# A change to a kernel

A Trainium2 kernel in raw Bass. Each change is traced through the code before it is run; then its result is given, and at the end why.

## The inputs

From the reference program:

~~~python
D_MODEL = 2048
BATCH = 1
SEQ = 256
DEPTH = 1
MIX_WIDTH = D_MODEL
POOL_WIDTH = MIX_WIDTH // 2
POOL_WINDOWS = (2, 4, 8, 16)
POOL_GROUP = POOL_WIDTH // len(POOL_WINDOWS)
ATTN_WIDTH = MIX_WIDTH - POOL_WIDTH
HEAD_DIM = 128
N_HEADS = ATTN_WIDTH // HEAD_DIM
DILATED_PATTERNS = ((128, 1), (512, 4), (2048, 16))
MAX_WINDOW = max(w for w, _ in DILATED_PATTERNS)
Q_BLOCK = 128
IN_WIDTH = POOL_WIDTH + 3 * ATTN_WIDTH
D_FF = 4 * D_MODEL
NORM_EPS = 1e-6
N_MEM = 256
D_MIX = D_MODEL
D_DELTA = D_MIX // 2
D_CONV = D_MIX - D_DELTA
DN_HEADS = 8
DN_HEAD_DIM = D_DELTA // DN_HEADS
DN_CONV_W = 4
DN_CHUNK = 64
CF_CONV_W = 31
XA_HEADS = 4
XA_HEAD_DIM = D_MODEL // XA_HEADS
D_FF_2 = 4 * D_MODEL
EPS = 1e-6
D_IN = 4 * D_DELTA + 2 * DN_HEADS + 2 * D_CONV
_drawn_inputs = setup_inputs
def setup_inputs(seed=0):
    out = dict(first_inputs(seed))
    for name, value in second_inputs(seed + 1).items():
        if name != "x":
            out[name + "_2"] = value
    return out
def setup_inputs(seed=0):
    import zlib
    import numpy as np
    out = dict(_drawn_inputs(seed))
    spreads = {}
    factors = {'norm_mix_g_2': 3.596,
     'dn_norm_g_2': 8.0,
     'cf_dw_b_2': 3.221,
     'cf_ln_g_2': 20.3,
     'cf_ln_b_2': 23.556,
     'norm_xa_g_2': 8.0,
     'norm_mem_g_2': 8.0,
     'norm_mlp_g_2': 12.62,
     'norm_final_g_2': 22.649}
    for name, (base, spread) in spreads.items():
        noise = np.random.default_rng([zlib.crc32(name.encode()), seed]).standard_normal(out[name].shape)
        drawn = base * np.exp(spread * noise) if base else spread * noise
        out[name] = __import__('jax').numpy.asarray(drawn.astype(out[name].dtype))
    for name, factor in factors.items():
        out[name] = (out[name] * factor).astype(out[name].dtype)
    return out
~~~

## The kernel

This version passes the check below. Parts that the changes do not touch are left out, as marked.

~~~python
from contextlib import ExitStack
import numpy as np
import concourse.bass as bass
from concourse import mybir
F32 = mybir.dt.float32
F32R = mybir.dt.float32r
ACT = mybir.ActivationFunctionType
ALU = mybir.AluOpType
AX_X = mybir.AxisListType.X
P = 128
T = 256
TT = T // P
# ... lines 13 to 18 left out
COLS = 1024
BANK = 512
STEP = 2
# ... lines 22 to 24 left out
SIDE = 32
HEADS = 8
HD = 128
CHUNK = 64
# ... lines 29 to 34 left out
XHD = D // XHEADS
# ... lines 36 to 38 left out
LEVELS = 6
# ... lines 40 to 42 left out
    same = (i[:, None] // CHUNK) == (i[None, :] // CHUNK)
# ... lines 44 to 68 left out
class Own:
    def __init__(self, eng, sem):
        self.eng, self.sem, self.n = eng, sem, 0
    def mark(self, ins):
        self.n += 1
        ins.then_inc(self.sem, 1)
    def wait(self):
        self.eng.wait_ge(self.sem, self.n)
def build(nc, x, mem, vectors, squares, alibi, pool_avg, w_in, pool_w, pool_scale, w_out, w_up, w_down,
          final_g, w_in2, a_log, dt_bias, w_out2, wq, wk, wv, wo, w1, w2, final_g2, out):
    ctx = ExitStack()
    with ctx:
# ... lines 81 to 85 left out
        def at(name, shape, where, dtype=F32):
# ... lines 87 to 93 left out
        SQ = at("squares", [P, 11, P], 112)
# ... lines 95 to 103 left out
        IDENT, TRI, SAME, NEGMASK, ONES = (SQ[:, n, :] for n in range(5))
# ... lines 105 to 170 left out
        LT = units_at("lower_t", 5)
        ATT = units_at("attn_t", 4)
        XT = units_at("inverse_t", 3)
        PAIRS = HEADS
        XP = at("inverse", [P, PAIRS, P], slot(0))
        XM = at("inverse_half", [P, PAIRS, P], slot(0) + 4)
        WL = at("level_product", [P, PAIRS, P], slot(7))
        XN = at("inverse_half_t", [P, PAIRS, P], slot(7) + 4)
        OFF_DIAGONAL = at("level_masks", [P, LEVELS - 2, P], slot(10) + 4)
# ... lines 180 to 224 left out
        ps = ctx.enter_context(nc.psum_tensor("ps", [P, 8, BANK], F32))
# ... lines 226 to 330 left out
        w_done = sem("w_done")
        wl_ready = sem("wl_ready")
        xw_done = sem("xw_done")
        inv_done = sem("inv_done")
        inv_a = sem("inv_a")
# ... lines 336 to 445 left out
        def move(eng, name, tokens, landed, before):
# ... lines 447 to 458 left out
            for i in tokens:
                for g in range(P // SIDE):
                    if name in ("bq", "bv"):
                        eng.dma_start(rs[g * SIDE:(g + 1) * SIDE, i].rearrange("p t h c -> p (t h c)"),
                                      rt[i * SIDE:(i + 1) * SIDE, g].rearrange("p t h c -> p (t h c)")).then_inc(landed, 16)
                    else:
                        eng.dma_start(rs[g * SIDE:(g + 1) * SIDE, :, i].rearrange("p t m r -> p t (m r)"),
                                      rt[i * SIDE:(i + 1) * SIDE, :, g * T:(g + 1) * T]).then_inc(landed, 16)
# ... lines 467 to 483 left out
            k = CONV * QK_TILES + n * HEADS + c
            return VEC[:, 1, k:k + 1]
        def dw_tap(j, c):
            k = j * HEADS + c
# ... lines 488 to 493 stand in the diff
            sp.dma_start(SQ[:, 0, :], squares[:, 0, :]).then_inc(gains_landed, 16)
            sp.dma_start(VEC_RAW[:, 0, :], vectors[0]).then_inc(gains_landed, 16)
            def load(s, src):
                if s >= NRAW:
# ... lines 498 to 504 left out
            def load_x(n, first, end):
                cols = slice(first * P, end * P)
                sp.dma_start(X[:, :, cols], x.rearrange("(t p) d -> p t d", p=P)[:, :, cols]).then_inc(x_landed[n], 16)
            def load_mlp(m, s0, p_m, h, up, down):
                rows = down.rearrange("(h s j p) n -> h s p j n", h=2, j=STEP, p=P)
                for half in range(2):
# ... lines 511 to 519 left out
                    for d in range(2):
                        for k in range(HK // STEP):
                            load(h0 + 4 * PS + d * (HK // STEP) + k, rows[half, k, :, :, d * COLS:(d + 1) * COLS])
# ... lines 523 to 552 left out
            sp.dma_start(OFF_DIAGONAL[:], squares[:, 11:, :]).then_inc(sq_landed, 16)
# ... lines 554 to 575 left out
        def _(pool):
# ... lines 577 to 585 left out
            def root(n, width, power=None, times=None):
                cols = slice(TT * n, TT * n + TT)
                power = halves[:, 0:TT] if power is None else power
                pool.wait_ge(sq_done, TT * (n + 1))
                own.mark(pool.tensor_scalar(ms[:, cols], ss[:, cols], 1.0 / width, EPS, ALU.mult, ALU.add))
                own.wait()
                pool.wait_ge(halves_ready, 2)
                last = pool.tensor_tensor(rstd[:, cols], ms[:, cols], power, ALU.pow)
                if times is not None:
                    own.mark(last)
                    own.wait()
                    last = pool.tensor_tensor(rstd[:, cols], rstd[:, cols], rstd[:, TT * times:TT * times + TT], ALU.mult)
# ... lines 598 to 666 left out
            for t in range(TT):
                col = slice(TT * N_F2 + t, TT * N_F2 + t + 1)
                part = ss_part[:, t:t + 1]
# ... lines 670 to 678 left out
        def _(pe):
            def gains_turn():
                pe.wait_ge(gains_landed, 32)
                pe.transpose(ps[:, 0, 0:P], VEC_RAW[:, 0, :], IDENT).then_inc(vec_turned, 1)
# ... lines 683 to 835 left out
            def turn_rows(src, group, done):
                for c in range(HEADS):
                    for t in range(TT):
                        last = pe.transpose(ps[:, 4 * group + c // 2, (c % 2) * T + t * P:(c % 2) * T + (t + 1) * P], src(c, t), IDENT)
# ... lines 840 to 845 left out
            def turn_probs(h):
# ... lines 847 to 850 left out
                pe.transpose(ps[:, 2 + s, 0:P], S1[:, s, 0:P], IDENT)
                pe.transpose(ps[:, 2 + s, P:T], S1[:, s, P:T], IDENT)
                pe.transpose(ps[:, 2 + s, T:NS], S1[:, s, T:NS], IDENT).then_inc(probs_turned, 1)
# ... lines 854 to 904 left out
            gemm_pass(S_OUT, P_OUT, during_out_a, H_OUT)
            gemm_pass(S_OUT + PS, P_OUT + 1)
            mlp(0, S_MLP, P_MLP, H_MLP)
            def turn_back(src, group, done):
                for t in range(TT):
# ... lines 910 to 918 stand in the diff
                    stationary(H_IN2)
                    pe.wait_ge(ba_split, 2)
                    for f in range(KT):
                        if f:
                            pe.matmul(ps[0:NBA, 4, 0:T], BAW[:, f, 0:NBA], HLO[:, f, :], start=False, stop=False)
# ... lines 924 to 927 left out
                elif (k, j) == (PS - 1, 0):
                    pe.wait_ge(ba_columns, 1)
                    for t in range(TT):
                        last = pe.transpose(ps[:, 5, 2 * t * NBA:2 * (t + 1) * NBA], BAT[0:2 * NBA, t * P:(t + 1) * P], IDENT[0:2 * NBA, 0:2 * NBA])
# ... lines 932 to 945 left out
            def during_v(k, j):
                if (k, j) == (2, 0):
                    left(P_IN2 + 1)
                    pe.transpose(ps[0:U16, 4, 0:P], gcs[:].rearrange("p t h -> p (t h)"), IDENT).then_inc(rows_ready, 1)
            def during_z(k, j):
                if (k, j) == (1, 0):
                    left(P_IN2 + 2)
                    pe.wait_ge(silu_ready, 2)
                    turn_back(COUT, 0, conv_back)
            def during_ga(k, j):
# ... lines 956 to 962 stand in the diff
                if k == 2:
                    left(P_IN2 + 3)
                    pe.wait_ge(qn_ready, 1)
                    turn_rows(lambda h, t: QTOK[:, t, h * HD:(h + 1) * HD], 1, qk2_turned)
                elif k == 3:
# ... lines 968 to 982 left out
                        t, h = u // HEADS, u % HEADS
                        last = pe.matmul(ps[:, 4 + u // 4, (u % 4) * P:(u % 4 + 1) * P],
                                         KT2[:, h, t * P:(t + 1) * P], with_[:, h, t * P:(t + 1) * P], start=True, stop=True)
                    last.then_inc(gram_done, 1)
            def during_gb(k, j):
# ... lines 988 to 1003 stand in the diff
                if k == 4:
                    pe.wait_ge(ht_lo, KT * (H_MEM + 1))
                    pe.wait_ge(v_ready, 1)
                    for u in range(U16):
                        t, h = u // HEADS, u % HEADS
                        last = pe.matmul(ps[:, 4 + u // 4, (u % 4) * P:(u % 4 + 1) * P], XT[:, u, :], VTOK[:, t, h * HD:(h + 1) * HD], start=True, stop=True)
                    last.then_inc(uw_done, 1)
                elif k == 5:
                    pe.wait_ge(uw_ready, 1)
                    pe.wait_ge(kbg_ready, 1)
                    for h in range(HEADS):
                        for t in range(TT):
                            last = pe.matmul(ps[:, 4 + h // 2, (h % 2) * T + t * P:(h % 2) * T + (t + 1) * P],
                                             KBG[:, t, h, :], XT[:, t * HEADS + h, :], start=True, stop=True)
                    last.then_inc(uw_done, 1)
            def during_wk1(k, j):
# ... lines 1020 to 1023 left out
                rows = slice(r, r + CHUNK)
                if k == 0:
                    return
                if k % 2 == 0:
# ... lines 1028 to 1031 left out
                    other = slice(CHUNK - r, P - r)
                    for h in range(HEADS):
                        tokens = slice(t * P + r, t * P + r + CHUNK)
                        pe.matmul(ps[rows, 4 + h // 4, (h % 4) * P:(h % 4 + 1) * P], WT[:, h, tokens], ST[:, h, :], start=True, stop=True)
                        last = pe.matmul(ps[other, 6 + h // 4, (h % 4) * P:(h % 4 + 1) * P], QT2[:, h, tokens], ST[:, h, :], start=True, stop=True)
                    last.then_inc(ws_done, 1)
                else:
# ... lines 1039 to 1044 left out
                    if n + 1 < T // CHUNK:
                        for h in range(HEADS):
                            last = pe.matmul(ps[:, 4 + h // 4, (h % 4) * P:(h % 4 + 1) * P], KTOK[rows, t, h * HD:(h + 1) * HD], U[rows, t, h, :], start=True, stop=True)
# ... lines 1048 to 1087 left out
            pe.wait_ge(inv_a, 2)
# ... lines 1089 to 1162 left out
        def _(act):
            own = Own(act, act_own)
            def split_next(s):
# ... lines 1166 to 1171 left out
                act.activation(WHI[:, s % NSPLIT], RAW[:, s % NRAW], ACT.Copy).then_inc(hi_ready, 1)
# ... lines 1173 to 1177 left out
            def split_tiles(h, g, first, end, group):
                for k in range(first, end):
                    act.wait_ge(turned, TURNED[h] + k // 2 + 1)
                    v = ps[:, 4 * group + (k % 8) // 2, (k % 2) * T:(k % 2 + 1) * T]
                    if g is None:
                        act.activation(HHI[:, k, :], v, ACT.Copy).then_inc(ht_hi, 1)
                    else:
                        act.activation(HHI[:, k, :], v, ACT.Copy, scale=gain(g(k))).then_inc(ht_hi, 1)
            def split_blocks(h, g0, half):
                wait_landed(act, (h, half))
                for m in range(KT // 2):
                    k = KT // 2 * half + m
                    act.activation(HHI[:, k, :].rearrange("p (j r) -> p j r", r=SIDE),
                                   blocks_of((h, half))[1][:, :, :, m, :].rearrange("p t i r -> p (t i) r"), ACT.Copy, scale=gain(g0 + k)).then_inc(ht_hi, 1)
            def left(s_end, p, t, dst, func=ACT.Copy, norm=None):
# ... lines 1193 to 1197 left out
                scale = 1.0
                if norm is not None:
                    act.wait_ge(rstd_ready, norm + 1)
                    scale = rstd_of(norm, t)
                act.activation(dst, ps[:, g:g + 2, :].rearrange("p b n -> p (b n)"), func, scale=scale).then_inc((out0, out1)[t], 1)
# ... lines 1203 to 1205 left out
            def mlp(m, s_m, p_m, norm, h, g_of):
                for half in range(2):
                    s0, p0, q0 = s_m + half * HALF_STEPS, p_m + half * HALF_PASSES, 8 * m + 4 * half
                    def hidden_hi(p):
                        act.wait_ge(hidden_squared, q0 + p + 1)
                        for t in range(TT):
                            act.activation(AHI[:, 8 * p:8 * p + 8, t * P:(t + 1) * P].rearrange("p m (i r) -> p m i r", r=SIDE),
                                           RS[:, t].rearrange("p i m r -> p m i r"), ACT.Copy).then_inc(at_hi, 1)
# ... lines 1214 to 1235 left out
            def turned_probs(h):
# ... lines 1237 to 1240 left out
                act.activation(PT1[:, s, :], ps[:, 2 + s, 0:NS], ACT.Copy).then_inc(pt_ready, 1)
# ... lines 1242 to 1247 left out
            act.activation(WHI[:, 0, 0], RAW[:, 0, 0], ACT.Copy).then_inc(first_hi, 1)
            act.wait_ge(raw_landed[0], 16)
            act.activation(WHI[:, 0, 1], RAW[:, 0, 1], ACT.Copy).then_inc(hi_ready, 1)
            split_tiles(H_IN, lambda k: G_IN + k, STEP, 2 * STEP, 1)
            for n in range(4):
                for k in range(PS):
# ... lines 1254 to 1264 left out
                    elif n in (1, 2) and k == 5:
                        wait_landed(act, ("aq", "ak")[n - 1])
                        act.activation((QT, KTT)[n - 1][:].rearrange("p h (j r) -> p h j r", r=SIDE),
                                       RS_U[:].rearrange("p t i m r -> p m (t i) r"), ACT.Copy).then_inc((qt_ready, kt_ready)[n - 1], 1)
# ... lines 1269 to 1283 left out
            for n in range(2):
                for k in range(PS):
                    if n > 0 or k >= AHEAD:
                        split_next(S_OUT + n * PS + k)
                    if (n, k) == (0, 2):
                        act.wait_ge(pooled, 1)
                        act.activation(DT[:].rearrange("p h t -> p (h t)"), ps[:, 4:8, :].rearrange("p b n -> p (b n)"), ACT.Copy).then_inc(pooled_ready, 1)
# ... lines 1291 to 1302 left out
            act.activation(BAW[:, :, 0:NBA], BARAW[:], ACT.Copy).then_inc(ba_split, 1)
            flat_low = ps[:, 0:4, :].rearrange("p b n -> p (b n)")
            flat_high = ps[:, 4:8, :].rearrange("p b n -> p (b n)")
            def conv_load(n):
# ... lines 1307 to 1310 left out
                act.activation(CIN[:, :, CONV - 1:].rearrange("p c (j r) -> p c j r", r=SIDE), RS[:].rearrange("p t i m r -> p m (t i) r"), ACT.Copy).then_inc(cin_ready, 1)
# ... lines 1312 to 1314 left out
            def back_store(n, dst):
                wait_landed(act, ("bq", None, "bv")[n])
                act.activation(dst[:, 0, :].rearrange("p (h i c) -> p h i c", h=HEADS, c=SIDE),
                               (RS_BQ, None, RS_BV)[n][:, :, 0].rearrange("p i h c -> p h i c"), ACT.Copy).then_inc(sec0, 1)
            def conv_store(dst, group):
                act.wait_ge(conv_back, 1)
                act.activation(dst[:, 0, :], ps[:, 4 * group:4 * group + 2, :].rearrange("p b n -> p (b n)"), ACT.Copy).then_inc(sec0, 1)
# ... lines 1322 to 1337 left out
            for k in range(PS):
# ... lines 1339 to 1341 left out
                elif k == 1:
# ... lines 1343 to 1347 left out
                    act.activation(sp_e[:], sp_e[:], ACT.Exp, scale=-1.0).then_inc(spe_ready, 1)
                elif k == 3:
                    conv_load(0)
                elif k == 5:
                    act.wait_ge(gate_summed, 1)
                    act.activation(egl[:].rearrange("p (t b) h -> p b t h", b=2), ps[:, 0:2, 32:48].rearrange("p b (t h) -> p b t h", h=HEADS), ACT.Exp)
                    act.activation(gcs[:].rearrange("p t h -> p (t h)"), ps[:, 0, 0:U16], ACT.Copy).then_inc(gcs_ready, 1)
# ... lines 1355 to 1361 left out
            for k in range(PS):
# ... lines 1363 to 1367 left out
                elif k in (4, 5):
                    if k == 4:
                        act.wait_ge(rows_ready, 1)
                        act.activation(GROWS[0:U16, :], ps[0:U16, 4, 0:P], ACT.Copy).then_inc(diag_ready, 1)
# ... lines 1372 to 1390 left out
            for k in range(PS):
# ... lines 1392 to 1395 left out
                if k in (2, 3, 4):
                    act.wait_ge(qk2_turned, k - 1)
                    dst = (QT2, KT2, KBT)[k - 2]
                    act.activation(dst[:].rearrange("p h t -> p (h t)"), flat_high, ACT.Copy).then_inc(qk2_ready, 1)
# ... lines 1400 to 1403 left out
                    act.activation(DEC[:], DEC[:], ACT.Exp).then_inc(decay_ready, 1)
            for k in range(PS):
                split_next(S_IN2 + 5 * PS + k)
                if k == 0:
                    left(S_IN2 + 5 * PS, P_IN2 + 4, 0, GA[:, 0, :], norm=N_IN2)
# ... lines 1409 to 1415 stand in the diff
                        rows, cols = slice(r, r + SIDE), slice(r + SIDE, r + CHUNK)
                        last = act.activation(XT[rows, 0:PAIRS, cols], ps[rows, 4:6, :].rearrange("p b (u c) -> p (b u) c", c=P)[:, :, cols],
                                              ACT.Copy, scale=-1.0)
                    last.then_inc(inv_a, 1)
            for k in range(PS):
                split_next(S_KV + k)
                if k == 0:
                    left(S_KV, P_IN2 + 5, 0, GBT[:, 0, :], ACT.Sigmoid, N_IN2)
                    split_turned(H_MEM, lambda k: G_MEM + k, 0, 1)
                    left(S_KV, P_IN2 + 5, 1, GBT[:, 1, :], ACT.Sigmoid, N_IN2)
                elif k == 2:
                    split_turned(H_MEM, lambda k: G_MEM + k, 1, 1)
                elif k == 3:
                    wait_landed(act, "gl")
                    act.wait_ge(pad31_ready, 1)
                    act.activation(CIN31[:, :, DW - 1:].rearrange("p c (j r) -> p c j r", r=SIDE), RS_U[:].rearrange("p t i m r -> p m (t i) r"), ACT.Copy).then_inc(c31_in, 1)
                    act.wait_ge(c31_in, 1)
                    act.wait_ge(bke_ready, 1)
                    for t in range(TT):
                        for h in range(HEADS):
                            last = act.activation(KBG[:, t, h, :], KTOK[:, t, h * HD:(h + 1) * HD], ACT.Copy, scale=bke[:, t, h:h + 1])
                    last.then_inc(kbg_ready, 1)
                elif k == 4:
                    act.wait_ge(uw_done, 1)
                    act.activation(U[:].rearrange("p t h d -> p (t h d)"), flat_high, ACT.Copy).then_inc(uw_ready, 1)
                elif k == 5:
                    act.wait_ge(uw_done, 2)
                    act.activation(WT[:].rearrange("p h t -> p (h t)"), flat_high, ACT.Copy).then_inc(uw_ready, 1)
                elif k == 6:
                    act.wait_ge(kbg_ready, 1)
                    act.wait_ge(exps_ready, 1)
                    for t in range(TT):
                        for h in range(HEADS):
                            v = KTOK[:, t, h * HD:(h + 1) * HD]
                            last = act.activation(v, v, ACT.Copy, scale=kd[:, t, h:h + 1])
                    last.then_inc(kdec_ready, 1)
            for k in range(PS):
# ... lines 1453 to 1456 left out
                if k == 1:
                    act.wait_ge(state_done, 1)
                    act.activation(ST[:], ps[:, 4:6, :].rearrange("p b (h d) -> p (b h) d", d=HD), ACT.Copy).then_inc(state_ready, 1)
                elif k == 3:
                    act.wait_ge(attn_done, 1)
                    act.activation(O[0:CHUNK, 0], ps[0:CHUNK, 6:8, :].rearrange("p b (h d) -> p (b h) d", d=HD), ACT.Copy).then_inc(qs_ready, 1)
                elif k % 2 == 0 and k:
                    n = k // 2
                    t, rows = n // 2, slice(CHUNK * (n % 2), CHUNK * (n % 2) + CHUNK)
                    other = slice(CHUNK - rows.start, P - rows.start)
                    act.wait_ge(ws_done, n)
                    act.activation(O[rows, t], ps[other, 6:8, :].rearrange("p b (h d) -> p (b h) d", d=HD), ACT.Copy).then_inc(qs_ready, 1)
            for k in range(PS):
# ... lines 1470 to 1482 left out
                if k in (5, 6):
                    t = k - 5
                    for h in range(HEADS):
                        u = t * HEADS + h
                        last = act.activation(O[:, t, h, :], O[:, t, h, :], ACT.Copy, scale=orst[:, u:u + 1])
# ... lines 1488 to 1495 left out
            for k in range(PS):
# ... lines 1497 to 1503 left out
                elif k in (3, 4):
                    act.wait_ge(c_final, k - 2)
                    for c in range(4 * k - 12, 4 * k - 8):
                        act.activation(CS[:, c, :], COUT31[:, c, :], ACT.Silu, scale=dw_vec(1, c), bias=dw_vec(2, c)).then_inc(cs_ready, 1)
                        act.wait_ge(cs_ready, c + 1)
                        act.activation(HHI[:, HEADS + c, :], CS[:, c, :], ACT.Copy).then_inc(ht_hi, 1)
            for k in range(PS):
                split_next(S_OUT2 + PS + k)
                if k in (1, 3):
                    n = (k - 1) // 2
                    wait_landed(act, ("xk0", "xk1")[n])
                    act.activation(KXT[:, 8 * n:8 * n + 8, :].rearrange("p h (j r) -> p h j r", r=SIDE),
                                   (RS_XQ, RS_U)[n][:].rearrange("p t i m r -> p m (t i) r"), ACT.Copy).then_inc(kx_ready, 1)
                elif k == 6:
                    split_blocks(H_XQ, G_XQ, 0)
            def xprobs_of(h, b0):
# ... lines 1520 to 1523 left out
                for q in range(TT):
                    last = act.activation(PX[:, s, q, :], ps[:, b0 + s, q * T:(q + 1) * T], ACT.Exp, bias=nmax[:, s, q:q + 1],
                                          scale=float(XHD) ** -0.5, accum_out=den[:, h, q:q + 1])
                last.then_inc(xprobs, 1)
            def xturned_probs(h, b0):
# ... lines 1529 to 1532 left out
                act.activation(PXT[:, s].rearrange("p k t -> p (k t)"), ps[:, b0 + 2 + s, :], ACT.Copy).then_inc(xpt, 1)
            for n in range(2):
                for k in range(PS):
# ... lines 1536 to 1543 left out
                    elif (n, k) == (1, 2):
                        act.wait_ge(kx_turned, 1)
                        act.activation(QXT[:, 0:8, :].rearrange("p k t -> p (k t)"), flat_high, ACT.Copy).then_inc(kx_ready, 1)
# ... lines 1547 to 1556 left out
            act.activation(QXT[:, 8:16, :].rearrange("p k t -> p (k t)"), flat_low, ACT.Copy).then_inc(kx_ready, 1)
# ... lines 1558 to 1577 left out
            def scale_early(t, c):
# ... lines 1579 to 1581 left out
                act.activation(v, v, ACT.Copy, scale=rstd_of(N_F2, t)).then_inc(early_final, 1)
# ... lines 1583 to 1593 left out
        def _(dve):
            own = Own(dve, dve_own)
            def split_next(s):
# ... lines 1597 to 1600 left out
                dve.tensor_tensor(WLO[:, s % NRAW], RAW[:, s % NRAW], WHI[:, s % NSPLIT].bitcast(F32), ALU.subtract).then_inc(lo_ready, 1)
            def split_turned(h, g, half, group):
                split_tiles(h, g, KT // 2 * half, KT // 2 * (half + 1), group)
            def split_tiles(h, g, first, end, group):
                for k in range(first, end):
                    dve.wait_ge(ht_hi, KT * h + k // 2 * 2 + 2)
                    v = ps[:, 4 * group + (k % 8) // 2, (k % 2) * T:(k % 2 + 1) * T]
                    if g is None:
                        dve.tensor_tensor(HLO[:, k, :], v, HHI[:, k, :].bitcast(F32), ALU.subtract).then_inc(ht_lo, 1)
                    else:
                        dve.scalar_tensor_tensor(HLO[:, k, :], v, gain(g(k)), HHI[:, k, :].bitcast(F32), ALU.mult, ALU.subtract).then_inc(ht_lo, 1)
            def turn(name, rows, p):
                if name in RT_AFTER:
                    wait_landed(dve, RT_AFTER[name])
                for t, o in enumerate((out0, out1)):
                    dve.wait_ge(o, p + 1)
                    dve.transpose(blocks_of(name)[0][:, t, :].rearrange("p (g m r) -> p g m r", g=P // SIDE, r=SIDE),
                                  rows[:, t, :].rearrange("p (m g r) -> p g m r", g=P // SIDE, r=SIDE)).then_inc(blocks_turned, 1)
            def turn_residual(h, half):
                turn((h, half), X[:, :, COLS * half:COLS * (half + 1)], X_PASS[h] + half)
            def turn_conv(name, n):
# ... lines 1622 to 1624 left out
                for t in range(TT):
                    dve.transpose(blocks_of(name)[0][:, :, t],
                                  COUT[:, :, t * P:(t + 1) * P].rearrange("p h (j r) -> p j h r", r=SIDE)).then_inc(blocks_turned, 1)
            def split_blocks(h, g0, half):
                for m in range(KT // 2):
                    k = KT // 2 * half + m
                    dve.wait_ge(ht_hi, KT * h + k // 2 * 2 + 2)
                    dve.scalar_tensor_tensor(HLO[:, k, :].rearrange("p (j r) -> p j r", r=SIDE),
                                             blocks_of((h, half))[1][:, :, :, m, :].rearrange("p t i r -> p (t i) r"), gain(g0 + k),
                                             HHI[:, k, :].bitcast(F32).rearrange("p (j r) -> p j r", r=SIDE),
                                             ALU.mult, ALU.subtract).then_inc(ht_lo, 1)
# ... lines 1636 to 1643 left out
            def add_residual(s_end, p, c0):
                for t, o in enumerate((out0, out1)):
# ... lines 1646 to 1651 left out
                    dve.tensor_tensor(v, ps[:, g:g + 2, :].rearrange("p b n -> p (b n)"), v, ALU.add).then_inc(o, 1)
# ... lines 1653 to 1655 left out
            def add_scaled(s_end, p, c0, norm):
                dve.wait_ge(rstd_ready, norm + 1)
                for t, o in enumerate((out0, out1)):
# ... lines 1659 to 1664 left out
                    dve.scalar_tensor_tensor(v, ps[:, g:g + 2, :].rearrange("p b n -> p (b n)"), rstd_of(norm, t), v, ALU.mult, ALU.add).then_inc(o, 1)
# ... lines 1666 to 1668 left out
            def mlp(m, s_m, p_m, norm, h, g_of):
                for half in range(2):
                    s0, p0, q0 = s_m + half * HALF_STEPS, p_m + half * HALF_PASSES, 8 * m + 4 * half
                    def turned_blocks(p):
                        g = 4 * GROUPS[p0 + p]
                        wait_landed(dve, RT_AFTER["m", q0 + p])
                        for t, o in enumerate((out0, out1)):
# ... lines 1676 to 1680 left out
                            dve.transpose(RT[:, t, :].rearrange("p (g m r) -> p g m r", g=P // SIDE, r=SIDE),
                                          columns.rearrange("p (m g r) -> p g m r", g=P // SIDE, r=SIDE)).then_inc(o, 1)
# ... lines 1683 to 1686 left out
                    def hidden_lo(p):
                        for t in range(TT):
                            dve.wait_ge(at_hi, TT * (q0 + p) + t + 1)
                            tiles = slice(8 * p, 8 * p + 8), slice(t * P, (t + 1) * P)
                            dve.tensor_tensor(ALO[:, tiles[0], tiles[1]].rearrange("p m (i r) -> p m i r", r=SIDE),
                                              RS[:, t].rearrange("p i m r -> p m i r"),
                                              AHI[:, tiles[0], tiles[1]].bitcast(F32).rearrange("p m (i r) -> p m i r", r=SIDE), ALU.subtract).then_inc(at_lo, 1)
# ... lines 1694 to 1756 left out
            dve.tensor_tensor(WLO[:, 0, 0], RAW[:, 0, 0], WHI[:, 0, 0].bitcast(F32), ALU.subtract).then_inc(first_lo, 1)
            dve.wait_ge(hi_ready, 1)
            dve.tensor_tensor(WLO[:, 0, 1], RAW[:, 0, 1], WHI[:, 0, 1].bitcast(F32), ALU.subtract).then_inc(lo_ready, 1)
# ... lines 1760 to 1814 left out
            dve.tensor_tensor(BAW[:, :, NBA:], BARAW[:], BAW[:, :, 0:NBA].bitcast(F32), ALU.subtract).then_inc(ba_split, 1)
            low = ps[:, 0:4, :].rearrange("p b n -> p (b n)")
            high = ps[:, 4:8, :].rearrange("p b n -> p (b n)")
            def conv4_tap(n, j):
# ... lines 1819 to 1824 left out
                for c in range(HEADS):
# ... lines 1826 to 1828 left out
                    else:
                        if c == 0:
                            own.wait()
                        last = dve.scalar_tensor_tensor(COUT[:, c, :], src, weight, COUT[:, c, :], ALU.mult, ALU.add)
                    if j < CONV - 1:
                        own.mark(last)
                if j == CONV - 1:
                    last.then_inc(conv_done, 1)
            def conv31_taps(first, end):
                for j in range(first, end):
                    for c in range(HEADS):
                        src = CIN31[:, c, j:j + T]
                        if j == 0:
                            last = dve.tensor_scalar(COUT31[:, c, :], src, dw_tap(j, c), dw_vec(0, c), ALU.mult, ALU.add)
                        else:
                            if c == 0:
                                dve.wait_ge(c31_own, HEADS * j)
                            last = dve.scalar_tensor_tensor(COUT31[:, c, :], src, dw_tap(j, c), COUT31[:, c, :], ALU.mult, ALU.add)
# ... lines 1847 to 1849 left out
            def back_store(n, dst):
                wait_landed(dve, ("bq", None, "bv")[n])
                dve.tensor_copy(dst[:, 1, :].rearrange("p (h i c) -> p h i c", h=HEADS, c=SIDE),
# ... lines 1853 to 1862 left out
            def sum_squares(n):
                dve.wait_ge(l2_sq, n + 1)
                dve.tensor_reduce(l2[:, n, :], SQT[:].rearrange("p t h d -> p (t h) d"), AX_X, ALU.add).then_inc(l2_sum, 1)
            def softplus_gate():
                dve.wait_ge(spe_ready, 1)
                own.mark(dve.tensor_scalar(sp_z[:], sp_e[:], 2.0, None, ALU.add))
                own.wait()
                own.mark(dve.reciprocal(sp_z[:], sp_z[:]))
                own.wait()
                own.mark(dve.tensor_tensor(sp_z[:], sp_z[:], sp_e[:], ALU.mult))
                own.wait()
                own.mark(dve.tensor_tensor(sp_q[:], sp_z[:], sp_z[:], ALU.mult))
                own.wait()
                own.mark(dve.tensor_scalar(sp_p[:], sp_q[:], 1.0 / (2 * LOG_TERMS - 1), None, ALU.mult))
                for n in range(LOG_TERMS - 2, 0, -1):
                    own.wait()
                    own.mark(dve.scalar_tensor_tensor(sp_p[:], sp_p[:], 1.0 / (2 * n + 1), sp_q[:], ALU.add, ALU.mult))
                own.wait()
                own.mark(dve.scalar_tensor_tensor(sp_p[:], sp_p[:], 1.0, sp_z[:], ALU.add, ALU.mult))
                own.mark(dve.tensor_scalar(adt[:], adt[:], 0.0, None, ALU.max))
                own.wait()
                own.mark(dve.scalar_tensor_tensor(sp_p[:], sp_p[:], 2.0, adt[:], ALU.mult, ALU.add))
                own.wait()
# ... lines 1886 to 1893 stand in the diff
                return units.rearrange("p u c -> p (u c)")
            def halves_of(lv):
                return each_pair(SQ[:, 5 + lv, :])
            high_units = ps[:, 4:8, :].rearrange("p b (u c) -> p (b u) c", c=P)
            for k in range(AHEAD, PS):
# ... lines 1899 to 1908 left out
                elif k == 7:
                    dve.wait_ge(ba_turned, 1)
                    dve.wait_ge(rstd_ready, N_IN2 + 1)
                    for t in range(TT):
                        own.mark(dve.tensor_scalar(ba[:, t, :], ps[:, 5, (2 * t + 1) * NBA:2 * (t + 1) * NBA], rstd_of(N_IN2, t), None, ALU.mult))
                    own.wait()
                    for t in range(TT):
                        last = dve.scalar_tensor_tensor(ba[:, t, :], ps[:, 5, 2 * t * NBA:(2 * t + 1) * NBA], rstd_of(N_IN2, t), ba[:, t, :], ALU.mult, ALU.add)
                    last.then_inc(ba_out, 1)
            for k in range(PS):
                split_next(S_IN2 + PS + k)
                if k == 0:
# ... lines 1921 to 1923 left out
                    own.mark(dve.tensor_tensor(adt[:], ba[:, :, HEADS:NBA], dtb[:].unsqueeze(1).broadcast_to([P, TT, HEADS]), ALU.add))
# ... lines 1925 to 1929 left out
                elif 3 <= k < 3 + CONV:
                    if k == 6:
                        dve.wait_ge(gcs_ready, 1)
                        dve.tensor_tensor(kd[:].rearrange("p t h -> p (t h)"), ps[:, 0, 16:16 + U16], gcs[:].rearrange("p t h -> p (t h)"), ALU.subtract).then_inc(kd_sub, 1)
# ... lines 1934 to 1965 left out
            for k in range(PS):
# ... lines 1967 to 1978 left out
                elif k == 4:
                    dve.wait_ge(gates_landed, 64)
                    own.mark(dve.tensor_tensor(DEC[:], DEC[:], gcs[:].rearrange("p t h -> p (t h)").unsqueeze(2).broadcast_to([P, U16, P]), ALU.subtract))
                elif k == 5:
# ... lines 1983 to 1986 left out
                    dve.tensor_tensor(DEC[:], DEC[:], NEGMASK.unsqueeze(1).broadcast_to([P, U16, P]), ALU.add).then_inc(decsub_ready, 1)
                elif k in (6, 7):
                    dve.wait_ge(gram_done, k - 5)
                    dve.wait_ge(decay_ready, 1)
                    dst = LT if k == 6 else ATT
                    dve.tensor_tensor(dst[:].rearrange("p u c -> p (u c)"), high, DEC[:].rearrange("p u c -> p (u c)"), ALU.mult).then_inc(gram_ready, 1)
# ... lines 1993 to 1999 stand in the diff
                xpt = XT[:, 0:PAIRS, :]
                if k == 0:
                    left(S_IN2 + 5 * PS, P_IN2 + 4, GA[:, 1, :], N_IN2)
                    own.wait()
                    own.mark(dve.tensor_tensor(xpt, eye, WL[:], ALU.subtract))
                elif k == 1:
                    own.wait()
                    dve.tensor_tensor(XM[:], XP[:], halves_of(1), ALU.mult).then_inc(xm_ready, 1)
                elif k <= LEVELS:
                    if k > 2:
                        own.mark(dve.transpose(flat(xpt), flat(XP[:])))
                        own.wait()
                        dve.tensor_tensor(XN[:], xpt, halves_of(k - 1), ALU.mult).then_inc(xn_ready, 1)
# ... lines 2013 to 2019 stand in the diff
                        own.mark(dve.tensor_tensor(XT[:, PAIRS:, :], XP[:], each_pair(TRI), ALU.mult))
                split_next(S_IN2 + 5 * PS + k)
                if k == 0:
                    own.wait()
                    own.mark(dve.transpose(flat(XP[:]), flat(xpt)))
                elif k == 1:
# ... lines 2026 to 2032 stand in the diff
                    dve.wait_ge(inv_done, 1)
# ... lines 2034 to 2040 stand in the diff
            for k in range(PS):
                split_next(S_KV + k)
                if k == 0:
                    split_turned(H_MEM, lambda k: G_MEM + k, 0, 1)
                    dve.wait_ge(out0, P_IN2 + 6)
# ... lines 2046 to 2056 left out
            for k in range(PS):
# ... lines 2058 to 2060 left out
                rows = slice(r, r + CHUNK)
                if k == 0:
                    dve.wait_ge(uw_ready, 1)
                elif k % 2 == 0:
                    dve.wait_ge(ws_done, n)
                    dve.tensor_tensor(U[rows, t], U[rows, t], two(4)[rows], ALU.subtract).then_inc(vn_ready, 1)
                else:
                    if 1 <= n < T // CHUNK - 1:
                        dve.wait_ge(state_done, n + 1)
                        dve.wait_ge(sd_ready, n)
                        dve.tensor_tensor(ST[:], SD[:], two(4), ALU.add).then_inc(state_ready, 1)
                    if r:
                        seen = slice(CHUNK if t == 0 else 0, P)
                        dve.wait_ge(qs_ready, (1, 4)[t])
                        own.mark(dve.tensor_tensor(O[seen, t], O[seen, t], eg[seen, t, :].unsqueeze(2).broadcast_to([seen.stop - seen.start, HEADS, HD]), ALU.mult))
                        own.wait()
                        dve.wait_ge(attn_done, t + 1)
                        dve.tensor_tensor(O[seen, t], O[seen, t], two(6)[seen], ALU.add).then_inc(o_ready, 1)
# ... lines 2079 to 2091 left out
            for k in range(PS):
# ... lines 2093 to 2101 left out
                elif k == 1:
                    dve.wait_ge(c_summed, 1)
                    for n in range(2):
                        v = COUT31[:, 4 * n:4 * n + 4, :]
                        dve.scalar_tensor_tensor(v, ps[:, 0, 0:T].unsqueeze(1).broadcast_to([P, 4, T]), -1.0 / COLS, v,
                                                 ALU.mult, ALU.add).then_inc(c_centred, 1)
                elif k == 2:
                    dve.wait_ge(c_sq_summed, 1)
                    dve.tensor_scalar(LN_VAR[:], ps[:, 1:3, 0], 1.0 / COLS, EPS, ALU.mult, ALU.add).then_inc(c_var, 1)
                    dve.wait_ge(c_rstd, 1)
                    for t in range(TT):
                        last = dve.tensor_scalar(LN_DIAG[:, t, :], IDENT, LN_RSTD[:, t:t + 1], None, ALU.mult)
# ... lines 2114 to 2118 left out
                elif k in (3, 4):
                    for c in range(4 * k - 12, 4 * k - 8):
                        dve.wait_ge(ht_hi, KT * H_OUT2 + HEADS + c + 1)
                        dve.tensor_tensor(HLO[:, HEADS + c, :], CS[:, c, :], HHI[:, HEADS + c, :].bitcast(F32), ALU.subtract).then_inc(ht_lo, 1)
# ... lines 2123 to 2132 left out
            def xmaxima(h, b0):
# ... lines 2134 to 2137 left out
                own.mark(dve.tensor_reduce(nmax[:, s, :], ps[:, b0 + s, :].rearrange("p (q k) -> p q k", q=TT), AX_X, ALU.max))
# ... lines 2139 to 2186 left out
            def add_last(t, c):
                dve.wait_ge(last_done, 2 * t + c + 1)
                v = X[:, t, COLS + c * BANK:COLS + (c + 1) * BANK]
                dve.scalar_tensor_tensor(v, ps[:, 4 * GROUPS[-1] + 2 * t + c, :], rstd_of(N_MLP2, t), v, ALU.mult, ALU.add).then_inc(last_added, 1)
            def gain_last(t, c):
                dve.wait_ge(last_added, 2 * t + c + 1)
                cols = slice(COLS + c * BANK, COLS + (c + 1) * BANK)
                dve.tensor_tensor(LAST[:, t, c * BANK:(c + 1) * BANK], X[:, t, cols], GB[:, cols], ALU.mult).then_inc(gained, 1)
# ... lines 2195 to 2209 left out
def kernel(**inputs):
# ... lines 2211 to 2215 left out
    def rows(*names):
# ... lines 2217 to 2244 left out
~~~

## The check

Each version is built for the chip and then run in the instruction-level simulator with its race detector on. The run must end, and the outputs must be finite and agree with the reference within bounds. A version can fail by a data race, a semaphore race, a deadlock, NaN or inf, wrong values, a read of memory that it has not written, or a refusal by the build. The simulator fills memory that was never written with NaN and refuses most reads of bytes that still belong to an earlier tile.

## Change 1, to the kernel above

~~~diff
--- before.py
+++ after.py
@@ -488,6 +488,9 @@
             return VEC[:, 2 + k // 124, k % 124:k % 124 + 1]
         def blocks(w):
             return w.rearrange("(s j p) n -> s p j n", j=STEP, p=P)
+        def by_bank(units):
+            return units.rearrange("p (b u) c -> p b u c", u=2)
+        w_units, xw_units = (ps[:, 4:8, 2 * P * n:2 * P * (n + 1)].rearrange("p b (u c) -> p b u c", c=P) for n in range(2))
         block = ctx.enter_context(nc.Block())
         @block.sync
         def _(sp):
@@ -910,9 +913,18 @@
                     for c in range(HEADS):
                         last = pe.transpose(ps[:, 4 * group + 2 * t + c // 4, (c % 4) * P:(c % 4 + 1) * P], src[:, c, t * P:(t + 1) * P], IDENT)
                 last.then_inc(done, 1)
-            def pairs(lhs, rhs, bank):
-                for h in range(PAIRS):
-                    last = pe.matmul(ps[:, bank + h // 4, (h % 4) * P:(h % 4 + 1) * P], lhs[:, h, :], rhs[:, h, :], start=True, stop=True)
+            def unit(part, h):
+                return 4 + h // 2, 2 * P * part + h % 2 * P
+            def last_unit(part, h):
+                return 4 + 2 * part + h // 4, h % 4 * P
+            def pairs(lhs, rhs, part, place=unit, groups=range(P // SIDE), out=0, left_of=0, right_of=0):
+                for n in range(PAIRS):
+                    for g in groups:
+                        h = (n + 2 * g) % PAIRS
+                        own, of_out, of_left, of_right = (slice(b * SIDE, (b + 1) * SIDE) for b in (g, g ^ out, g ^ left_of, g ^ right_of))
+                        bank, c = place(part, h)
+                        c += of_right.start
+                        last = pe.matmul(ps[of_out, bank, c:c + SIDE], lhs[own, h, of_left], rhs[own, h, of_right], start=True, stop=True)
                 return last
             def during_q(k, j):
                 if (k, j) == (PS - 2, 0):
@@ -956,7 +968,7 @@
                 if (k, j) == (7, 1):
                     pe.wait_ge(gram_ready, 2)
                     for h in range(HEADS):
-                        last = pe.transpose(ps[:, 4 + h // 4, (h % 4) * P:(h % 4 + 1) * P], LT[:, HEADS + h, :], IDENT)
+                        last = pe.transpose(ps[:, 4 + h // 2, (h % 2) * P:(h % 2 + 1) * P], LT[:, HEADS + h, :], IDENT)
                     last.then_inc(lp_turned, 1)
                 if j:
                     return
@@ -988,16 +1000,17 @@
                 if 2 <= k <= LEVELS:
                     if j == 0:
                         pe.wait_ge(xm_ready, k - 1)
-                        pairs(LT, XM, 4).then_inc(w_done, 1)
+                        across = int(k == LEVELS)
+                        pairs(LT, XM, 0, out=across, left_of=across).then_inc(w_done, 1)
                     elif k < LEVELS:
                         pe.wait_ge(wl_ready, k - 1)
                         pe.wait_ge(xn_ready, k - 1)
-                        pairs(XN, WL, 6).then_inc(xw_done, 1)
+                        pairs(XN, WL, 1).then_inc(xw_done, 1)
                     else:
                         pe.wait_ge(inv_a, 1)
                         pe.wait_ge(xn_ready, k - 1)
-                        pairs(WL, XN, 4)
-                        pairs(XN, WL, 6).then_inc(inv_done, 1)
+                        pairs(WL, XN, 0, last_unit, groups=(1, 3), out=1, left_of=1)
+                        pairs(XN, WL, 1, last_unit, groups=(0, 2), right_of=1).then_inc(inv_done, 1)
             def during_wk0(k, j):
                 if j:
                     return
@@ -1409,7 +1422,7 @@
                 elif k == LEVELS:
                     act.wait_ge(w_done, k - 1)
                     act.wait_ge(xw_done, k - 2)
-                    act.activation(WL[:], ps[:, 4:6, :].rearrange("p b (u c) -> p (b u) c", c=P), ACT.Copy).then_inc(inv_a, 1)
+                    act.activation(by_bank(WL[:]), w_units, ACT.Copy).then_inc(inv_a, 1)
                     act.wait_ge(inv_done, 1)
                     act.wait_ge(inv_b, 1)
                     for r in (0, CHUNK):
@@ -1886,8 +1899,6 @@
                 dve.wait_ge(ea_ready, 1)
                 dve.scalar_tensor_tensor(gate[:], sp_p[:], -1.0, alog[:].unsqueeze(1).broadcast_to([P, TT, HEADS]), ALU.mult, ALU.mult).then_inc(gate_ready, 1)
             eye = IDENT.unsqueeze(1).broadcast_to([P, PAIRS, P])
-            w_units = ps[:, 4:6, :].rearrange("p b (u c) -> p (b u) c", c=P)
-            xw_units = ps[:, 6:8, :].rearrange("p b (u c) -> p (b u) c", c=P)
             def each_pair(m):
                 return m.unsqueeze(1).broadcast_to([P, PAIRS, P])
             def flat(units):
@@ -1993,7 +2004,7 @@
                     if k == 7:
                         dve.wait_ge(lp_turned, 1)
                         dve.wait_ge(gram_ready, 1)
-                        own.mark(dve.tensor_tensor(LT[:, 0:PAIRS, :], LT[:, 0:PAIRS, :], w_units, ALU.add))
+                        own.mark(dve.tensor_tensor(by_bank(LT[:, 0:PAIRS, :]), by_bank(LT[:, 0:PAIRS, :]), w_units, ALU.add))
                         own.wait()
                         own.mark(dve.tensor_tensor(WL[:], LT[:, 0:PAIRS, :], each_pair(SQ[:, 5, :]), ALU.mult))
             for k in range(PS):
@@ -2013,7 +2024,7 @@
                     if k < LEVELS:
                         dve.wait_ge(w_done, k - 1)
                         dve.wait_ge(sq_landed, 32)
-                        dve.tensor_tensor(WL[:], w_units, each_pair(OFF_DIAGONAL[:, k - 2, :]), ALU.mult).then_inc(wl_ready, 1)
+                        dve.tensor_tensor(by_bank(WL[:]), w_units, by_bank(each_pair(OFF_DIAGONAL[:, k - 2, :])), ALU.mult).then_inc(wl_ready, 1)
                     else:
                         dve.wait_ge(xn_ready, k - 1)
                         dve.tensor_tensor(xpt, xpt, each_pair(TRI), ALU.mult).then_inc(inv_b, 1)
@@ -2026,7 +2037,7 @@
                     dve.tensor_tensor(XN[:], xpt, halves_of(1), ALU.mult).then_inc(xn_ready, 1)
                 elif k < LEVELS:
                     dve.wait_ge(xw_done, k - 1)
-                    own.mark(dve.tensor_tensor(XP[:], XP[:], xw_units, ALU.subtract))
+                    own.mark(dve.tensor_tensor(by_bank(XP[:]), by_bank(XP[:]), xw_units, ALU.subtract))
                     own.wait()
                     dve.tensor_tensor(XM[:], XP[:], halves_of(k), ALU.mult).then_inc(xm_ready, 1)
                 elif k == LEVELS:
@@ -2034,7 +2045,7 @@
                     own.wait()
                     for r in (0, CHUNK):
                         rows, cols = slice(r, r + SIDE), slice(r + SIDE, r + CHUNK)
-                        last = dve.tensor_scalar(XT[rows, PAIRS:, cols], xw_units[rows, :, cols], -1.0, None, ALU.mult)
+                        last = dve.tensor_scalar(XT[rows, PAIRS:, cols], ps[rows, 6:8, :].rearrange("p b (u c) -> p (b u) c", c=P)[:, :, cols], -1.0, None, ALU.mult)
                     last.then_inc(inv_b, 1)
                 else:
                     dve.tensor_tensor(heads(VTOK), heads(VTOK), per_head(beta[:]), ALU.mult).then_inc(v_ready, 1)
~~~

### Trace

1. The diff, in order.
 - Builder scope: adds `by_bank`; `w_units` = ps banks 4-7, columns 0:256; `xw_units` = banks 4-7, columns 256:512.
 - PE: `unit`, `last_unit`, and a `pairs` that issues 32x32x32 matmuls.
 - PE, `during_ga`: the LT transposes go to bank 4+h//2 instead of 4+h//4.
 - PE, `during_gb`: the W, XW and two final products take parts, block offsets and groups. Semaphores `w_done`, `xw_done`, `inv_done` are unchanged.
 - ACT: the level 6 copy into WL reads the new `w_units`.
 - DVE: the old views go; the LT add, the WL mask, the XP subtraction and the final XT read take new views.

2. Addresses. For h=0..7, `unit(0,h)` gives banks 4,4,5,5,6,6,7,7 with columns 0 or 128; `unit(1,h)` adds 256. The view `p b (u c)` with u=2 gives h = 2b+u, which agrees with `by_bank` on WL, LT and XP. The transposes write (h%2)*P, the same place as part 0. `last_unit(0,h)` gives banks 4,5, part 1 banks 6,7, at (h%4)*128; the final reads `ps[rows, 4:6]` and `ps[rows, 6:8]` flatten in that order. The largest column is 256+128+96+32 = 512, the bank end.

3. Operand legality. The new views have three free dims (b, u, c). The kernel already gives `tensor_tensor` and `activation` three free dims, as in the ALO split and the `egl` activation. Each tensor_tensor has one PSUM input. A matmul takes K=32 at partitions 32g for both operands and writes 32 partitions at 32(g^out). The Trainium skill's TensorE page permits tiles starting at 0/32/64/96, row from SBUF and column from PSUM. Both inputs start on `own`, so they agree.

4. Do row tiles collide in PSUM? Row tile g writes only quadrant g^out within a call. For n=0, h=0,2,4,6 for g=0..3, so banks 4,5,6,7. For n=7, h=7,1,3,5: banks 7,4,5,6. Final call one has groups 1,3: n=0 gives h=2,6, banks 4,5, quadrants 0,2. Call two has groups 0,2: h=0,4, banks 6,7, quadrants 0,2. Row tiles 1 and 0 share quadrant 0 but never a bank. The PSUM page's collision between row tiles needs one bank and quadrant, so none is met within a call or between the two final calls.

5. Does sharing banks 4-7 between W and XW put PE against a reader? Level 2: PE waits `xm_ready` 1, writes W, `w_done` 1. DVE waits `w_done` 1, reads, increments `wl_ready` to 1. PE waits for that before XW, `xw_done` 1. DVE waits `xw_done` 1, reads, then XM gives `xm_ready` 2, which gates W at level 3. Level 4 repeats with 3. Level 5: `xw_done` 4, then `xm_ready` 5. Level 6: W gives `w_done` 5; ACT waits `w_done` 5 and `xw_done` 4, reads, `inv_a` 1; PE waits `inv_a` 1 before the last products. DVE meanwhile touches only SBUF (`xpt`, XP, TRI). Reads and writes alternate throughout.

6. The LT transposes now reach banks 6,7. Is the second gram still being read there? PE waits `gram_ready` 2, incremented by the ATT multiply that reads `high`. DVE then waits `lp_turned` 1 before the LT add. The first W waits `xm_ready` 1, later than that add in DVE order, with `own.wait()` after it. This closes.

7. Algebra at levels 2 to 5. The old product summed over all 128 rows. XM is consumed only in diagonal 32-blocks, and active blocks are at most 32 wide. W[g,g] = LT[g,g].T @ XM[g,g]; the other W blocks are excluded by the level mask. XW[g,g] = XN[g,g].T @ WL[g,g]. These are every nonzero block of the earlier result.

8. What do the full-width reads find outside those blocks? In part 0 they find the transposes, written over all 128 columns and partitions. In part 1 they find the second gram result, which covered banks 4-7 fully (u//4, u%4 for 16 units). So those bytes are initialized and finite. The WL multiply masks them. The XP subtraction has no mask, so XP receives old gram values in off-diagonal 32-blocks. Can they reach the inverse?

9. Following that garbage: `dve.transpose` works in 32x32 blocks, as the VectorE page states, so it stays off-diagonal. XM and XN may carry it if `halves_of` is not confined to blocks, but every `pairs` call reads `XM[g,g]` and `XN[g,g]` only. WL from level 2 to 5 is read only at [g,g]. The garbage never enters a product.

10. Level 6. W[g^1,g] = LT[g,g^1].T @ XM[g,g], written to partitions g^1, columns 32g. That is the only nonzero term. The ACT copy also carries stale diagonal blocks of W, but the last calls read WL[1,0] and WL[3,2] in call one and WL[0,1] and WL[2,3] in call two, all fresh. Call one, g=1: output partitions 0:32, columns 32:64, = WL[1,0].T @ XN[1,1]. Call two, g=0: partitions 0:32, columns 32:64, = XN[0,0].T @ WL[0,1]. For g=3 and 2, partitions 64:96, columns 96:128. The readers use rows r:r+32 and columns r+32:r+64 for r=0,64, exactly those.

11. XT itself. Both halves are XP or xpt times TRI, followed by the overwrite of blocks [0,1] and [2,3]. TRI's definition is left out. The printed gate code subtracts `gcs` from chunk totals and uses a per-chunk `egl`, consistent with a TRI upper triangular inside each 64-chunk. Such a mask zeroes blocks [1,0], [3,2] and all cross-chunk blocks; finite times zero is zero. Blocks [0,1] and [2,3] pass the mask with garbage but are overwritten: ACT waits `inv_b` 1, after the xpt multiply; DVE has `own.wait()` after the XP multiply. No garbage remains under that mask.

12. Written bits. Every small matmul has start=True and stands alone. The PSUM page says first_mm clears bits, not data, so neighbouring units in a bank survive. The two final calls share one increment on the last matmul; the TensorE page says matmuls complete in program order even across tiles, so `inv_done` 1 covers both.

13. Later users of banks 4-7 meet the same final footprint as before: ACT on 4,5, DVE on 6,7. `v_ready` follows the DVE read in DVE order, and the waits for the ACT read are untouched. Python names: `own` inside `pairs` is local, `by_bank` and the views are defined in the scope enclosing all engine functions, and the old DVE views have replacements.

14. The riskiest new access is the unmasked `XP` minus `xw_units` over unwritten-this-pass columns. It is closed by the diagonal-only operands of `pairs`, the TRI multiplies and the overwrite of the two remaining blocks. The residue of risk is the hidden TRI mask and builder acceptance of 32x32 tiles. The forecast is a pass.

Verdict before the run: it passes the check (chance of passing: 87 in 100).

### Result

The version passed the check.

## Why change 1 passed

A near version failed with a data race:

~~~text
PsumBankConflict: PSUM bank conflict (core 0): PE WRITE(ps) and the earlier PE WRITE(ps) both use PSUM bank 4, partitions 0-31, and nothing orders them: the earlier instruction is PE instruction #5958 and engine PE is only synchronized with PE instructions through #5931. PSUM collision: two Tensor Engine matmuls from different row tiles (stationary operands at SBUF partitions 32 and 0, tiling mode 32x32) write the same PSUM bank quadrant (partitions 0-31 and 0-31) without ordering. The PE array runs different row tiles of one tiling mode concurrently; on trn2 this is NRT error 1004 (PSUM_COLLISION) at 4 or more fp32 columns per matmul and silently wrong sums at 1-2 columns.
[cut]
~~~

From that version to this one:

~~~diff
--- before.py
+++ after.py
@@ -914,11 +914,16 @@
                         last = pe.transpose(ps[:, 4 * group + 2 * t + c // 4, (c % 4) * P:(c % 4 + 1) * P], src[:, c, t * P:(t + 1) * P], IDENT)
                 last.then_inc(done, 1)
-            def pairs(lhs, rhs, part, groups=range(P // SIDE), out=0, left_of=0, right_of=0):
+            def unit(part, h):
+                return 4 + h // 2, 2 * P * part + h % 2 * P
+            def last_unit(part, h):
+                return 4 + 2 * part + h // 4, h % 4 * P
+            def pairs(lhs, rhs, part, place=unit, groups=range(P // SIDE), out=0, left_of=0, right_of=0):
                 for n in range(PAIRS):
                     for g in groups:
                         h = (n + 2 * g) % PAIRS
                         own, of_out, of_left, of_right = (slice(b * SIDE, (b + 1) * SIDE) for b in (g, g ^ out, g ^ left_of, g ^ right_of))
-                        c = 2 * P * part + h % 2 * P + of_right.start
-                        last = pe.matmul(ps[of_out, 4 + h // 2, c:c + SIDE], lhs[own, h, of_left], rhs[own, h, of_right], start=True, stop=True)
+                        bank, c = place(part, h)
+                        c += of_right.start
+                        last = pe.matmul(ps[of_out, bank, c:c + SIDE], lhs[own, h, of_left], rhs[own, h, of_right], start=True, stop=True)
                 return last
             def during_q(k, j):
@@ -1005,6 +1010,6 @@
                         pe.wait_ge(inv_a, 1)
                         pe.wait_ge(xn_ready, k - 1)
-                        pairs(WL, XN, 0, groups=(1, 3), out=1, left_of=1)
-                        pairs(XN, WL, 1, groups=(0, 2), right_of=1).then_inc(inv_done, 1)
+                        pairs(WL, XN, 0, last_unit, groups=(1, 3), out=1, left_of=1)
+                        pairs(XN, WL, 1, last_unit, groups=(0, 2), right_of=1).then_inc(inv_done, 1)
             def during_wk0(k, j):
                 if j:
@@ -1423,5 +1428,6 @@
                     for r in (0, CHUNK):
                         rows, cols = slice(r, r + SIDE), slice(r + SIDE, r + CHUNK)
-                        last = act.activation(by_bank(XT[rows, 0:PAIRS, cols]), w_units[rows, :, :, cols], ACT.Copy, scale=-1.0)
+                        last = act.activation(XT[rows, 0:PAIRS, cols], ps[rows, 4:6, :].rearrange("p b (u c) -> p (b u) c", c=P)[:, :, cols],
+                                              ACT.Copy, scale=-1.0)
                     last.then_inc(inv_a, 1)
             for k in range(PS):
@@ -2040,5 +2046,5 @@
                     for r in (0, CHUNK):
                         rows, cols = slice(r, r + SIDE), slice(r + SIDE, r + CHUNK)
-                        last = dve.tensor_scalar(by_bank(XT[rows, PAIRS:, cols]), xw_units[rows, :, :, cols], -1.0, None, ALU.mult)
+                        last = dve.tensor_scalar(XT[rows, PAIRS:, cols], ps[rows, 6:8, :].rearrange("p b (u c) -> p (b u) c", c=P)[:, :, cols], -1.0, None, ALU.mult)
                     last.then_inc(inv_b, 1)
                 else:
~~~

The riskiest spot is the pair of final products. `pairs(WL, XN, 0, last_unit, groups=(1, 3), out=1, left_of=1)` runs row tiles 1 and 3 and writes quadrants 0 and 2. The next call, `groups=(0, 2)` with `out=0`, runs row tiles 0 and 2 and writes the same two quadrants. No wait stands between the calls.

The message and the Trainium skill's PSUM page give the deciding rule: different row tiles of one tiling mode may not write one bank and quadrant unordered. `return 4 + 2 * part + h // 4, h % 4 * P` keeps the calls apart: part 0 uses banks 4 and 5, part 1 banks 6 and 7.

The near version used `4 + h // 2` for both parts. The first call's row tile 1 wrote bank 4, quadrant 0 at n=6 (h=0) and n=7 (h=1). The second call opened with row tile 0, h=0, in that quadrant. The message's partitions 32 and 0, bank 4, fit that call boundary. The message names no source line, but the two final calls are the only PE writes that the diff moves, and the moved version passed.

Elsewhere one call maps each row tile to its own quadrant, `g ^ out`. When the mapping flips at level 6, `pe.wait_ge(xm_ready, k - 1)` orders the new W behind the DVE read of the old XW, and `pe.wait_ge(inv_a, 1)` orders the final calls behind that W.

The trace in hindsight. The forecast was right. Step 4 decided it: it recounted `last_unit` and closed with "share quadrant 0 but never a bank", and step 5 supplied the waits between the other calls. Step 14 ranked the unmasked XP subtraction as the riskiest access, but the near run shows the bank split was the spot that broke. Step 11 inferred the left-out TRI mask, and step 7 leaned on level masks not printed. The result settles, for the checker, that the values agree within bounds and that the build takes the 32x32 tiles. Behaviour on the chip is not run.

To carry over. When full-array matmuls are split into 32-row tiles, list row tile, bank and output quadrant for every call, and compare across all calls that nothing orders, adjacent or not, as well as inside each call.
